# A change to a kernel

A Trainium2 kernel in raw Bass. Each change is traced through the code before it is run; then its result is given, and at the end why.

## The inputs

From the reference program:

~~~python
D_MODEL = 1024
BATCH = 1
SEQ = 1024
DEPTH = 2
DEC_BATCH = 8
DEC_SEQ = 8
PAST_LEN = 2048
PAGE_SIZE = 128
N_EVEN = (DEPTH + 1) // 2
N_ODD = DEPTH // 2
HEAD_DIM = 64
NSA_HEADS = 8
NSA_KV_HEADS = 2
NSA_GROUP = NSA_HEADS // NSA_KV_HEADS
CMP_BLOCK = 64
SEL_BLOCK = CMP_BLOCK
CMP_HIDDEN = 64
SEL_TOPK = 16
NSA_WINDOW = 512
SEL_FORCE = 1.0e4
SSM_HEADS = 8
SSM_HEAD_DIM = 64
SSM_D_INNER = SSM_HEADS * SSM_HEAD_DIM
SSM_GROUPS = 2
SSM_STATE = 128
SSM_CONV = 4
SSM_CHUNK = 128
SSM_CONV_DIM = SSM_D_INNER + 2 * SSM_GROUPS * SSM_STATE
SWA_HEADS = 16
SWA_KV_HEADS = 2
SWA_GROUP = SWA_HEADS // SWA_KV_HEADS
SWA_WINDOW = 128
FFN_HIDDEN = -(-8 * D_MODEL // (3 * 256)) * 256
Q_BLK = 128
RMS_EPS = 1e-6
NSA_WIDTH = NSA_HEADS * HEAD_DIM
NSA_KV_WIDTH = 2 * NSA_KV_HEADS * HEAD_DIM
EVEN_SPLITS = (NSA_WIDTH, NSA_KV_WIDTH, NSA_KV_WIDTH, NSA_KV_WIDTH, 3 * NSA_HEADS, SSM_D_INNER, SSM_CONV_DIM, SSM_HEADS)
EVEN_PROJ = sum(EVEN_SPLITS)
F32 = jnp.float32
~~~

The reference program's inputs, by name, type and shape:

~~~text
x_prompt: float32 [1, 1024, 1024]
x_sample: float32 [8, 8, 1024]
cache_nsa_cmp_kv: float32 [1, 160, 128, 2, 2, 64]
cache_nsa_slc_kv: float32 [1, 160, 128, 2, 2, 64]
state_nsa_win_kv: float32 [1, 8, 512, 2, 2, 64]
state_ssm: float32 [1, 8, 8, 64, 128]
state_ssm_conv: float32 [1, 8, 3, 1024]
state_swa_kv: float32 [1, 8, 128, 2, 2, 64]
page_table: int32 [8, 16]
norm_mix: float32 [2, 1024]
norm_ffn: float32 [2, 1024]
norm_final: float32 [1024]
w_in_even: float32 [1, 1024, 2848]
w_out_even: float32 [1, 1024, 1024]
cmp_pe_k: float32 [1, 64, 64]
cmp_w1_k: float32 [1, 64, 64, 64]
cmp_w2_k: float32 [1, 64, 64]
cmp_pe_v: float32 [1, 64, 64]
cmp_w1_v: float32 [1, 64, 64, 64]
cmp_w2_v: float32 [1, 64, 64]
ssm_conv_w: float32 [1, 4, 1024]
ssm_conv_b: float32 [1, 1024]
ssm_dt_bias: float32 [1, 8]
ssm_a_log: float32 [1, 8]
ssm_d: float32 [1, 8]
ssm_norm: float32 [1, 512]
w_in_odd: float32 [1, 1024, 1280]
w_out_odd: float32 [1, 1024, 1024]
swa_sinks: float32 [1, 16]
w_gate_up: float32 [2, 1024, 5632]
w_down: float32 [2, 2816, 1024]
~~~

## The kernel

This version passes the check below. Parts that the changes do not touch are left out, as marked.

~~~python
from contextlib import ExitStack
import numpy as np
import concourse.bass as bass
from concourse import mybir
F32 = mybir.dt.float32
F32R = mybir.dt.float32r
I32 = mybir.dt.int32
ALU = mybir.AluOpType
ACT = mybir.ActivationFunctionType
AX_X = mybir.AxisListType.X
P = 128
HALF = 64
D_MODEL = 1024
KC = D_MODEL // P
SEQ = 1024
NB = 8
DL = 8
TS = NB * DL
T = SEQ + TS
# ... lines 20 to 25 left out
HD = 64
G = 2
# ... lines 28 to 66 left out
def constants():
# ... lines 68 to 71 left out
    s0, s1 = slopes(G * R0), slopes(G * R1)
# ... lines 73 to 95 left out
    dn = t[:, None, None] - (j % DL)[None, None]
# ... lines 97 to 107 left out
    dn = t[:, None, None] - (j % DL)[None, None]
# ... lines 109 to 135 left out
        self.engine, self.sem, self.n = engine, sem, 0
# ... lines 137 to 140 left out
def build(nc, d, const):
    ctx = ExitStack()
    with ctx:
# ... lines 144 to 146 left out
        def sem(name):
            if name not in sems:
                sems[name] = ctx.enter_context(nc.semaphore(name))
            return sems[name]
        x0, h0, kv0, q0, z0, b0, w0 = 0, 8704, 17408, 24536, 28888, 33240, 42160
# ... lines 152 to 165 left out
        def at(start, *shape, parts=P):
            size = int(np.prod(shape))
            v = arena[0:parts, start:start + size]
            if len(shape) == 2:
                v = v.rearrange("p (a b) -> p a b", a=shape[0])
            if len(shape) == 3:
                v = v.rearrange("p (a b c) -> p a b c", a=shape[0], b=shape[1])
            if len(shape) == 4:
                v = v.rearrange("p (a b c e) -> p a b c e", a=shape[0], b=shape[1], c=shape[2])
            return v
# ... lines 176 to 189 left out
        ident = sb("ident", [P, P])
# ... lines 191 to 208 left out
        small = sb("small", [P, 64])
        ps = ctx.enter_context(nc.psum_tensor("ps", [P, 8, 512], F32))
# ... lines 211 to 318 left out
        CONV_W, CONV_B = 44, 76
# ... lines 320 to 333 left out
        cst = sqr[:].rearrange("p a b -> p (a b)")
# ... lines 335 to 364 left out
        def load(e, name, after=None):
# ... lines 366 to 380 left out
        def setup_dve(dve, E):
# ... lines 382 to 384 left out
            nc.vector.tensor_copy(sinkx.rearrange("p (h t) -> p h t", t=DL),
                                  row24[0:1, 0:16].unsqueeze(2).to_broadcast([1, 16, DL])).then_inc(sem("sinkx_set"), 1)
# ... lines 387 to 507 left out
        def norm_act(act, E, N):
# ... lines 509 to 514 left out
            nc.scalar.activation(rs_flat, rs_flat, ACT.Exp, scale=-0.5).then_inc(sem("norm_rstd"), 1)
            if N["split"]:
                for c in range(N["n"]):
                    act.wait_ge(sem("norm_raw"), E.after("norm_raw") + 1)
                    nc.scalar.copy(h_hi[c][:], h_raw[:, c]).then_inc(sem("norm_hi"), 1)
        def norm_dve(dve, E, N):
            v = nc.vector
            for c in range(1, N["n"], 2):
                dve.wait_ge(sem("norm_sq"), E.after("norm_sq", 2) + 2)
                v.tensor_tensor(N["sq"](c), N["sq"](c), N["sq"](c - 1), ALU.add).then_inc(sem("norm_pair"), 1)
# ... lines 525 to 628 left out
        def prep_act(act, E):
# ... lines 630 to 634 left out
            nc.scalar.activation(hv[1], hv[1], ACT.Exp, scale=-1.0).then_inc(sem("exp_dt"), 1)
        def prep_dve(dve, E):
# ... lines 637 to 660 left out
            v.tensor_tensor_scan(acum, hv[5], hv[0], 0.0, ALU.mult, ALU.add).then_inc(sem("dt_done"), 1)
# ... lines 662 to 696 left out
        def conv_act(act, E):
            act.wait_ge(sem("conv_stored"), 32)
            for c in range(XC):
                for out, taps in conv_taps(c):
                    i = nc.scalar.activation(out, taps[0], ACT.Identity, scale=cols[:, CONV_W + c:CONV_W + c + 1],
                                             bias=cols[:, CONV_B + c:CONV_B + c + 1])
# ... lines 703 to 723 left out
        def ssm_pe(pe, E):
            loaded(pe, "ssm_in")
            for c in range(NT):
# ... lines 727 to 730 left out
                for j in range(4):
                    nc.tensor.transpose(ps[0:n, 0, j * P:(j + 1) * P], xc[:, j, t], ident[:])
                for g in range(G):
                    nc.tensor.transpose(ps[0:n, 1, g * P:(g + 1) * P], xc[:, 4 + g, t], ident[:])
                    nc.tensor.matmul(ps[0:n, 2, g * P:g * P + n], xc[:, 4 + g, t], xc[:, 6 + g, t], start=True, stop=True)
                if c == PT:
                    nc.tensor.matmul(ps[0:TS, 1, 256:264], last_tok, dtok[0:TS, PT, 8:16], start=True, stop=True)
                    for h in range(SH):
                        j = h // 2
                        nc.tensor.matmul(ps[h % 2 * HD:(h % 2 + 1) * HD, 1, 272 + 8 * j:280 + 8 * j],
                                         ident[0:SH, h:h + 1].to_broadcast([SH, HD]),
                                         acum[:, SEQ + DL - 1:T:DL], start=True, stop=True)
                for h in range(SH):
                    mm = nc.tensor.matmul(ps[:, 3 + h // 4, (h % 4) * n:(h % 4 + 1) * n],
                                          ident[0:SH, h:h + 1].to_broadcast([SH, P]), acum[:, t], start=True, stop=True)
# ... lines 746 to 759 left out
                if c == PT - 1:
                    pe.wait_ge(sem("ssm_post_out"), PT)
                    for j in range(4):
                        mm = nc.tensor.transpose(ps[:, 5, j * P:(j + 1) * P], m_st[:, 2 * j:2 * j + 2], ident[:])
# ... lines 764 to 769 left out
            for b in range(NB + 1):
                if b < NB:
                    for j in range(4):
                        mm = nc.tensor.transpose(ps[:, 5 + 2 * (b % 2), j * P:(j + 1) * P], s0_in[:, b, j], ident[:])
# ... lines 774 to 790 left out
        def ssm_dve(dve, E):
            v, ch = nc.vector, E.chain
            loaded(dve, "ssm_in")
            for c in range(NT):
# ... lines 795 to 798 left out
                v.tensor_tensor(m_xdt[0:n], ps[0:n, 0].rearrange("p (h e) -> p h e", h=SH),
                                dtok[0:n, c, 0:8].unsqueeze(2).to_broadcast([n, SH, HD]), ALU.mult)
                if c == PT:
                    v.tensor_tensor(small[0:n, 0:8], ps[0:n, 1, 256:264], dtok[0:n, c, 8:16], ALU.subtract)
                v.tensor_tensor(m_cb[0:n, :, 0:n], ps[0:n, 2, 0:256].rearrange("p (g t) -> p g t", g=G)[:, :, 0:n],
                                (causal if c < PT else causal8).unsqueeze(1).to_broadcast([n, G, n]), ALU.mult)
                for g in range(G):
                    ac = ps[0:n, 3 + g, 0:4 * n].rearrange("p (h t) -> p h t", h=4)
                    dt = dtok[0:n, c, 8 + 4 * g:12 + 4 * g]
                    if c < PT:
                        v.tensor_tensor(small[0:n, 4 * g:4 * g + 4], ac[:, :, n - 1], dt, ALU.subtract)
                    i = v.tensor_tensor(m_seg[0:n, 4 * g:4 * g + 4, 0:n], ac, dt.unsqueeze(2).to_broadcast([n, 4, n]),
# ... lines 811 to 815 left out
                v.tensor_tensor(m_xw[0:n], m_xdt[0:n], small[0:n, 0:8].unsqueeze(2).to_broadcast([n, SH, HD]), ALU.mult)
                if c < PT:
                    ch(v.tensor_copy(small[:, 16:24], m_eac[:, :, n - 1]))
                for g in range(G):
                    e = m_eac[:, 4 * g:4 * g + 4, 0:n]
                    v.tensor_tensor(e, e, xc[:, 6 + g, t].unsqueeze(1).to_broadcast([P, 4, n]), ALU.mult)
                dve.wait_ge(sem("ssm_l"), c + 1)
                for g in range(G):
                    e = m_seg[0:n, 4 * g:4 * g + 4, 0:n]
                    i = v.tensor_tensor(e, e, m_cb[0:n, g, 0:n].unsqueeze(1).to_broadcast([n, 4, n]), ALU.mult)
# ... lines 826 to 831 left out
                else:
                    ch(v.tensor_tensor(m_st[:], m_st[:], small[:, 16:24].unsqueeze(2).to_broadcast([P, SH, HD]), ALU.mult))
                    v.tensor_tensor(m_st[:], m_st[:], ps[:, 5].rearrange("p (h e) -> p h e", h=SH), ALU.add)
                y = m_xdt[:].rearrange("p h e -> p (h e)").rearrange("p (j t) -> p j t", j=4)
                for j in range(4):
                    i = v.scalar_tensor_tensor(out=y[:, j], in0=xc[:, j, t], scalar=d_col[:, j:j + 1],
                                               in1=ps[:, 6, j * P:(j + 1) * P], op0=ALU.mult, op1=ALU.add)
# ... lines 839 to 843 left out
            t = slice(SEQ, T)
            dve.wait_ge(sem("s0t_used"), NB)
            y = m_cb[:].rearrange("p g t -> p (g t)").rearrange("p (j t) -> p j t", j=4)
            for j in range(4):
                i = v.scalar_tensor_tensor(out=y[:, j], in0=xc[:, j, t], scalar=d_col[:, j:j + 1],
                                           in1=ps[:, 6, j * TS:(j + 1) * TS], op0=ALU.mult, op1=ALU.add)
            ch(i)
            v.tensor_tensor(zT[:, :, t], zT[:, :, t], y, ALU.mult)
            for g in range(G):
                i = v.tensor_tensor(m_bd[g], m_bt[0:TS, g].unsqueeze(1).to_broadcast([TS, NB, SN]),
                                    own_seq.unsqueeze(2).to_broadcast([TS, NB, SN]), ALU.mult)
            i.then_inc(sem("bd_ready"), 1)
            for j in range(4):
                dve.wait_ge(sem("s_new_mm"), j + 1)
                for b in range(NB):
                    i = v.scalar_tensor_tensor(out=s0_in[:, b, j], in0=s0_in[:, b, j],
                                               scalar=small[:, 32 + 8 * j + b:33 + 8 * j + b],
                                               in1=ps[:, 2 * (j % 2) + b // 4, (b % 4) * SN:(b % 4 + 1) * SN],
                                               op0=ALU.mult, op1=ALU.add)
                i.then_inc(sem("s_new"), 1)
        def ssm_act(act, E):
            for c in range(NT):
                n = tile_n(c)
                act.wait_ge(sem("ssm_seg"), c + 1)
                if c == PT:
                    nc.scalar.activation(small[:, 32:64], ps[:, 1, 272:304], ACT.Exp)
                nc.scalar.copy(m_bt[0:n], ps[0:n, 1, 0:256].rearrange("p (g e) -> p g e", g=G))
                for g in range(G):
                    i = nc.scalar.activation(m_eac[:, 4 * g:4 * g + 4, 0:n],
                                             ps[:, 3 + g, 0:4 * n].rearrange("p (h t) -> p h t", h=4), ACT.Exp)
                i.then_inc(sem("ssm_act"), 1)
                nc.scalar.activation(small[0:n, 0:8], small[0:n, 0:8], ACT.Exp).then_inc(sem("ssm_de"), 1)
                act.wait_ge(sem("ssm_min"), c + 1)
                nc.scalar.activation(m_seg[0:n, :, 0:n], m_seg[0:n, :, 0:n], ACT.Exp).then_inc(sem("ssm_l"), 1)
            act.wait_ge(sem("ssm_fin_stored"), 16)
            for b in range(NB):
# ... lines 880 to 882 left out
                nc.scalar.copy(s0t, ps[:, 5 + 2 * (b % 2)]).then_inc(sem("s0t_ready"), 1)
# ... lines 884 to 900 left out
        hid_p = small[:, 0:32].rearrange("p (k n) -> p k n", k=2)
        kcp, vcp = cst[:, 0:PCB], cst[:, 128:256]
        cm, cden = cst[:, 256:320], cst[:, 320:384]
# ... lines 904 to 913 left out
        def cmp_pe(pe, E):
# ... lines 915 to 931 left out
            nc.tensor.transpose(ps[:, 3, 0:P], vcp, ident[:]).then_inc(sem("cmp_mm"), 1)
# ... lines 933 to 941 left out
            for i in range(PT):
                mm = nc.tensor.transpose(ps[:, 6 + i // 4, (i % 4) * P:(i % 4 + 1) * P], sc[:, i], ident[:])
            mm.then_inc(sem("cmp_mm"), 1)
        def cmp_act(act, E):
            for kv in range(2):
                act.wait_ge(sem("w1c_used"), kv + 1)
                nc.scalar.activation(hid_p[:, kv], ps[:, kv, 0:PT * G], ACT.Gelu_apprx_tanh, bias=peb[:, kv:kv + 1])\
                    .then_inc(sem("hid_p"), 1)
            act.wait_ge(sem("cmp_s"), 1)
            nc.scalar.activation(sc, sc, ACT.Exp).then_inc(sem("cmp_e"), 1)
        def cmp_dve(dve, E):
# ... lines 953 to 961 left out
            v.tensor_tensor(vbd, ps[:, 3, 0:P].unsqueeze(1).to_broadcast([P, R0, P]), cmp_diag, ALU.mult)
            dve.wait_ge(sem("cmp_mm"), 3)
            for g in range(G):
                s5, b5 = (x.rearrange("p i (r g n) -> p i r g n", r=R0, g=G)[:, :, :, g] for x in (sc, bias_cmp))
                i = v.tensor_tensor(s5, ps[:, 4 + g].rearrange("p (i r n) -> p i r n", i=PT, r=R0), b5, ALU.add)
# ... lines 967 to 970 left out
            v.tensor_tensor(s3, s3, cm.unsqueeze(2).to_broadcast([P, 64, PCB]), ALU.subtract).then_inc(sem("cmp_s"), 1)
            dve.wait_ge(sem("cmp_e"), 1)
            ch(v.tensor_reduce(cden, s3, AX_X, ALU.add))
            ch(v.tensor_scalar(cden, cden, 1e-30, None, ALU.max))
            ch(v.reciprocal(cden, cden))
# ... lines 976 to 979 left out
            v.tensor_tensor(s3, s3, cden.unsqueeze(2).to_broadcast([P, 64, PCB]), ALU.mult).then_inc(sem("cmp_p"), 1)
# ... lines 981 to 983 left out
        kS, kW = at(h0, 1, T)[:, 0], at(h0 + T, 1, T)[:, 0]
        bias_s = at(h0 + 2 * T, G, SEQ)
        bias_w = at(h0 + 2 * T + 2048, G, WIN0 + P)
        sp3 = [at(h0 + 2 * T + 3328 + k * 1024, 1, 1024)[:, 0] for k in range(3)]
# ... lines 988 to 991 left out
        negm, den8, scal = small[:, 0:4], small[:, 8:16], small[:, 16:24]
        loads["bias_in"] = [(bias_s, const["bias_slc"]), (bias_w, const["bias_win"])]
        UNITS = [(r, i, g, br) for r in range(R0) for i in range(PT) for g in range(G) for br in range(2)]
# ... lines 995 to 1004 left out
        def attn_pe(pe, E):
            for k, (dst0, col) in enumerate(((0, 256), (3, 512))):
                for i in range(NT):
                    n = tile_n(i)
                    mm = nc.tensor.transpose(ps[:, dst0 + i // 4, (i % 4) * P:(i % 4) * P + n],
                                             kvt[0:n, i, col:col + P], ident[0:n, 0:n])
# ... lines 1011 to 1013 left out
            n_units = len(UNITS)
            for step in range(n_units + 5):
                if step < n_units:
# ... lines 1017 to 1028 left out
                if 2 <= step < n_units + 2:
                    u = step - 2
                    pe.wait_ge(sem("at_exp"), u + 1)
                    for k in range(first_group[u], first_group[u + 1]):
# ... lines 1033 to 1035 left out
                        for b in range(n):
                            mm = nc.tensor.transpose(ps[:, 4 + k % 2, b * P:(b + 1) * P],
                                                     sp3[u % 3][:, (j + b) * P:(j + b + 1) * P], ident[:])
                        mm.then_inc(sem("at_tr"), 1)
                if 3 <= step < n_units + 3:
# ... lines 1041 to 1056 left out
                if step >= 8 and step % 4 == 0:
                    ri = step // 4 - 2
                    pe.wait_ge(sem("at_o"), ri + 1)
                    nc.tensor.transpose(ps[:, 6 + ri % 2, 384:512], ob[ri % 2].rearrange("p g e -> p (g e)"), ident[:])\
                        .then_inc(sem("at_ot"), 1)
        def copy_groups(e, copy, u, which):
            for k in range(first_group[u], first_group[u + 1]):
                _, j, n = groups[k]
                if k % 2 == which:
# ... lines 1066 to 1068 left out
                    copy(pt2[u % 2][:, j:j + n], ps[:, 4 + k % 2, 0:n * P].rearrange("p (j t) -> p j t", j=n))\
                        .then_inc(sem(f"at_copied{which}"), 1)
        def attn_dve(dve, E):
            v, ch = nc.vector, E.chain
            dve.wait_ge(sem("kt_tr"), 1)
            v.tensor_copy(kS[:], ps[:, 0:3].rearrange("p b c -> p (b c)")[:, 0:T]).then_inc(sem("kt_s"), 1)
            loaded(dve, "bias_in")
            n_units = len(UNITS)
            def finish(ri):
# ... lines 1078 to 1080 left out
                ch(v.reciprocal(scal[:, s:s + 4], den8[:, s:s + 4]))
# ... lines 1082 to 1088 left out
                for br in range(2):
                    for g in range(G):
                        k = g * 2 + br
                        ins = v.scalar_tensor_tensor(out=o[:, g], in0=bank[:, k * HD:(k + 1) * HD],
                                                     scalar=scal[:, s + k:s + k + 1], in1=o[:, g],
                                                     op0=ALU.mult, op1=ALU.add)
# ... lines 1095 to 1097 left out
            for step in range(n_units + 5):
                if step < n_units:
# ... lines 1100 to 1105 left out
                    bias = (bias_s, bias_w)[br]
# ... lines 1107 to 1111 left out
                    v.tensor_tensor_reduce(sp3[u % 3][:, 0:n],
                                           ps[:, 2 * (u % 2):2 * (u % 2) + 2].rearrange("p b c -> p (b c)")[:, 0:n],
                                           bias[:, g, bias.shape[2] - n:], -1.0, -NEG, ALU.add, ALU.min,
                                           negm[:, u % 4:u % 4 + 1]).then_inc(sem("at_scored"), 1)
                if 2 <= step < n_units + 2:
                    copy_groups(dve, v.tensor_copy, step - 2, 0)
                if step >= 7 and step % 4 == 3 and step // 4 - 1 < n_units // 4:
# ... lines 1119 to 1126 left out
        def attn_act(act, E):
            act.wait_ge(sem("kt_tr"), 2)
            nc.scalar.copy(kW, ps[:, 3:6].rearrange("p b c -> p (b c)")[:, 0:T]).then_inc(sem("kt_w"), 1)
            n_units = len(UNITS)
            def out(ri):
                r, i = UNITS[4 * ri][:2]
                act.wait_ge(sem("at_ot"), ri + 1)
                nc.scalar.copy(oN[:, r, toks(i)], ps[:, 6 + ri % 2, 384:512]).then_inc(sem("at_oT"), 1)
            for step in range(n_units + 5):
                if step < n_units:
# ... lines 1137 to 1142 left out
                    nc.scalar.activation(sp3[u % 3][:, 0:n], sp3[u % 3][:, 0:n], ACT.Exp, scale=-1.0,
                                         bias=negm[:, u % 4:u % 4 + 1], accum_out=den8[:, s:s + 1])\
                        .then_inc(sem("at_exp"), 1)
                if 2 <= step < n_units + 2:
                    copy_groups(act, nc.scalar.copy, step - 2, 1)
                if step >= 9 and step % 4 == 1:
                    out(step // 4 - 2)
            out(n_units // 4 - 1)
# ... lines 1151 to 1153 left out
        kts, ktw = at(kv0, NPAGE, P), at(kv0 + 2048, 4, P)
        rw = [at(kv0 + 2560 + s * 1024, 4, 256) for s in range(2)]
        dec_cmp, dec_blk = at(kv0 + 4608, 1, NCB)[:, 0], at(kv0 + 4640, 1, NCB)[:, 0]
        dec_off, dec_new = at(kv0 + 4672, 1, BLK)[:, 0], at(kv0 + 4736, NB // 2, TS)
        over, tok_rows = at(kv0 + 4992, 1, P)[:, 0], at(kv0 + 5120, NB // 2, P, parts=TS)
        pick, dec_win = at(kv0 + 5632, 1, 24)[:, 0], at(kv0 + 5656, 1, WIN0)[:, 0]
        pts, ptw = at(q0, NPAGE, P), at(q0 + 2048, 4, P)
        dw = at(q0 + 2560, 1, WIN0 + TS)[:, 0]
        earlier = at(q0 + 3136, 1, NCB * NCB)[:, 0]
        imp, selb = at(q0 + 4160, NB // 2, NCB), at(after_s, NB // 2, NCB + 1)
# ... lines 1164 to 1193 left out
        def dec_pe(pe, E):
# ... lines 1195 to 1214 left out
            for bp in range(NB // 2):
                for b2 in range(2):
# ... lines 1217 to 1219 left out
                    for j in range(5):
                        bank = group(k)
                        k += 1
                        for i in range(4):
                            src = rs[b][:, 4 * j + i, 0:P] if j < 4 else rw[b2][:, i, 0:P]
                            mm = nc.tensor.transpose(bank[:, i * P:(i + 1) * P], src, ident[:])
# ... lines 1226 to 1240 left out
                for j in range(6):
                    bank = group(k)
                    k += 1
                    if j < 5:
                        for i in range(4):
                            src = ds[:, 8 * j + 2 * i:8 * j + 2 * i + 2].rearrange("p a b -> p (a b)") if j < 4 \
                                else dw[:, i * P:(i + 1) * P]
                            mm = nc.tensor.transpose(bank[:, i * P:(i + 1) * P], src, ident[:])
                    else:
                        nc.tensor.transpose(bank[0:TS, 0:P], ds[:, NCB], ident[:])
                        nc.tensor.transpose(bank[0:TS, P:2 * P], dw[:, WIN0:], ident[:])
                        mm = nc.tensor.transpose(bank[0:NCB, 2 * P:3 * P], pc[:, bp], ident[:])
# ... lines 1253 to 1266 left out
        def dec_copies(e, copy, which, kinds, bp, b=None):
            for k, (kind, gp, gb, j) in enumerate(dgroups):
# ... lines 1269 to 1277 left out
                if kind == "k":
                    i = copy(kts[:, 4 * j:4 * j + 4], b4)
                elif kind == "kw":
                    i = copy(ktw, b4)
                elif kind == "p":
                    i = copy(pts[:, 4 * j:4 * j + 4], b4)
                elif kind == "pw":
                    i = copy(ptw, b4)
                else:
                    copy(ptx[:, 0:2], b4[0:TS, 0:2])
                    i = copy(ptx[0:NCB, 2], bank[0:NCB, 2 * P:3 * P])
                i.then_inc(sem(f"dt_cp{which}"), 1)
        def dec_act(act, E):
            act.wait_ge(sem("dt_cs"), 1)
            nc.scalar.activation(pc, pc, ACT.Exp).then_inc(sem("dt_ce"), 1)
            for bp in range(NB // 2):
                dec_copies(act, nc.scalar.copy, 1, ("k", "kw"), bp)
                act.wait_ge(sem("dt_ms"), bp + 1)
                nc.scalar.activation(ds, ds, ACT.Exp, scale=-1.0, bias=small[:, 0:1], accum_out=small[:, 2:3])
                act.wait_ge(sem("dt_mw"), bp + 1)
                nc.scalar.activation(dw, dw, ACT.Exp, bias=small[:, 1:2], accum_out=small[:, 3:4])\
                    .then_inc(sem("dt_e"), 1)
                dec_copies(act, nc.scalar.copy, 1, ("p", "pw", "px"), bp)
        def dec_dve(dve, E):
# ... lines 1302 to 1304 left out
            m4, d4 = small[:, 8:12], small[:, 12:16]
            gp = ra.rearrange("p a b -> p (a b)")[:, 0:96].rearrange("p (b n) -> p b n", b=4)
            ch(v.tensor_tensor(gp, ps[:, 1, 0:96].rearrange("p (b n) -> p b n", b=4),
                               pick.unsqueeze(1).to_broadcast([P, 4, 24]), ALU.mult))
            ch(v.tensor_reduce(grow, gp.rearrange("p b (h k) -> p b k h", k=3), AX_X, ALU.add))
            ch(v.tensor_tensor(pc, ps[:, 0, 0:P].rearrange("p (b n) -> p b n", b=4),
                               dec_cmp.unsqueeze(1).to_broadcast([P, 4, NCB]), ALU.add))
            ch(v.tensor_reduce(m4, pc, AX_X, ALU.max))
            v.tensor_tensor(pc, pc, m4.unsqueeze(2).to_broadcast([P, 4, NCB]), ALU.subtract).then_inc(sem("dt_cs"), 1)
            dve.wait_ge(sem("dt_ce"), 1)
            ch(v.tensor_reduce(d4, pc, AX_X, ALU.add))
            ch(v.reciprocal(d4, d4))
            v.tensor_tensor(pc, pc, d4.unsqueeze(2).to_broadcast([P, 4, NCB]), ALU.mult).then_inc(sem("dt_pc"), 1)
            dve.wait_ge(sem("dt_c"), 2)
            ch(v.tensor_copy(imp, ps[:, 2, 0:P].rearrange("p (b n) -> p b n", b=4)))
            for bp in range(NB // 2):
                other = imp[:, bp].unsqueeze(1).to_broadcast([P, NCB, NCB])
                this = imp[:, bp].unsqueeze(2).to_broadcast([P, NCB, NCB])
# ... lines 1323 to 1325 left out
                ch(v.tensor_tensor(ra, ra, rb, ALU.add))
                ch(v.tensor_reduce(selb[:, bp, 0:NCB], ra, AX_X, ALU.add))
            s = selb[:, :, 0:NCB]
            ch(v.tensor_scalar(s, s, TOPK - 1.5, -NEG, ALU.is_lt, ALU.mult))
            ch(v.tensor_scalar(s, s, NEG, None, ALU.add))
            v.tensor_tensor(s, s, dec_blk.unsqueeze(1).to_broadcast([P, 4, NCB]), ALU.add)
            v.memset(selb[:, :, NCB:], 0.0)
            ch(v.tensor_tensor(pc, pc, grow[:, :, 0:1].to_broadcast([P, 4, NCB]), ALU.mult))
            v.tensor_copy(small[:, 16:17], small[:, 8:9]).then_inc(sem("dt_sel"), 1)
            for bp in range(NB // 2):
                dec_copies(dve, v.tensor_copy, 0, ("k", "kw"), bp)
                dve.wait_ge(sem("dt_qk"), 2 * bp + 2)
                v.tensor_tensor(ds[:, 0:NCB], ps[:, 0:4].rearrange("p a (b c) -> p (a b) c", c=BLK),
                                dec_off.unsqueeze(1).to_broadcast([P, NCB, BLK]), ALU.add)
                v.tensor_tensor(ds[:, NCB], ps[:, 5, 0:TS], dec_new[:, bp], ALU.add)
                v.tensor_tensor(dw[:, 0:WIN0], ps[:, 4], dec_win, ALU.add)
                ch(v.tensor_tensor(dw[:, WIN0:], ps[:, 5, TS:2 * TS], dec_new[:, bp], ALU.add))
                v.tensor_tensor_reduce(ds, ds, selb[:, bp].unsqueeze(2).to_broadcast([P, NCB + 1, BLK]), -1.0, -NEG,
                                       ALU.add, ALU.min, small[:, 0:1]).then_inc(sem("dt_ms"), 1)
                ch(v.tensor_reduce(small[:, 1:2], dw, AX_X, ALU.max))
                v.tensor_scalar(small[:, 1:2], small[:, 1:2], -1.0, None, ALU.mult).then_inc(sem("dt_mw"), 1)
                dve.wait_ge(sem("dt_e"), bp + 1)
                ch(v.reciprocal(small[:, 4:6], small[:, 2:4]))
                ch(v.tensor_tensor(small[:, 4:6], small[:, 4:6], grow[:, bp, 1:3], ALU.mult))
                v.tensor_scalar(ds, ds, small[:, 4:5], None, ALU.mult)
                v.tensor_scalar(dw, dw, small[:, 5:6], None, ALU.mult).then_inc(sem("dt_p"), 1)
# ... lines 1352 to 1368 left out
        def residual_dve(dve, E):
            for u in range(KC):
                E.unit_wait(u % 2)
                for j, (a, b) in enumerate(SPLIT):
                    i = nc.vector.tensor_tensor(xT[:, u, a:b], xT[:, u, a:b], ps[:, 3 * (u % 2) + j, 0:b - a], ALU.add)
# ... lines 1374 to 1421 left out
        def ffn_act(act, E):
            for f, e in FGROUPS:
                for k in range(f, e):
# ... lines 1425 to 1430 left out
                    nc.scalar.copy(a_hi[k - f][:], a_raw[:, k - f]).then_inc(sem("hidden_hi"), 1)
# ... lines 1432 to 1438 left out
                    dve.wait_ge(unit_free[0], E.seen[0])
                    h = a_raw[:, k - f]
                    for j, (a, b) in enumerate(SPLIT):
                        i = v.tensor_tensor(h[:, a:b], h[:, a:b], ps[:, 3 + j, 0:b - a], ALU.mult)
                    i.then_inc(unit_free[1], 1)
                    dve.wait_ge(sem("hidden_hi"), E.after("hidden") + 1)
                    v.tensor_tensor(a_lo[k - f][:], h, f32(a_hi[k - f][:]), ALU.subtract).then_inc(sem("hidden_split"), 1)
                residual_dve(dve, E)
        oT1 = xc
        def proj1_pe(pe, E):
            token_major_pe(pe, E, [256])
            for rp in range(4):
                w = E.next_panel()
                for s in range(2):
                    mm = dense_unit(pe, E, s, range(KC), lambda n: w[:, n, s * P:(s + 1) * P], lambda k: hT[:, k])
                    mm.then_inc(unit_ready[s], 1)
                E.free_panel(unit_ready[1], E.seen[1])
        def proj1_out(E, ns, which, scaled, copy):
            token_major_out(E, ns, copy, which, [256], kvt1)
            for r in range(R1):
                if r % 2 != which:
                    E.pass_unit(r % 2)
                    continue
                E.unit_wait(which)
                for j, (a, b) in enumerate(SPLIT):
# ... lines 1464 to 1477 stand in the diff
                mm = nc.tensor.transpose(ps[:, i // 4, (i % 4) * P:(i % 4) * P + n], kvt1[0:n, i, 0:P], ident[0:n, 0:n])
# ... lines 1479 to 1485 stand in the diff
                        pe.wait_ge(sem("sw_scored"), step - 1)
                    for k in range(4):
                        i, g = 2 * i2 + k // 2, k % 2
                        half = slice(g * HD, (g + 1) * HD)
                        o = P if i == 0 else 0
                        c = (k // 2) * 2 * P
                        mm = nc.tensor.matmul(ps[:, 2 * (step % 2) + g, c + o:c + 2 * P],
# ... lines 1493 to 1500 stand in the diff
                        if u:
                            pe.wait_ge(sem(f"sw_copied{ii}"), u)
                        for k in range(4):
                            g, j = k // 2, k % 2
# ... lines 1505 to 1514 stand in the diff
                    if u >= 2:
                        pe.wait_ge(sem("sw_oT"), u - 1)
                    for k in range(4):
                        i, g = 2 * i2 + k // 2, k % 2
                        js = (1,) if i == 0 else (0, 1)
                        for j in js:
                            mm = nc.tensor.matmul(ps[:, 6 + u % 2, k * HD:(k + 1) * HD], pt1[u % 2][:, (k // 2) * 4 + g * 2 + j],
# ... lines 1522 to 1529 stand in the diff
                                                 o1[u % 2][:, 2 * ii:2 * ii + 2].rearrange("p g e -> p (g e)"), ident[:])
                    mm.then_inc(sem("sw_ot"), 1)
        def swa_copy(e, copy, u, ii):
            e.wait_ge(sem("sw_tr"), 2 * u + ii + 1)
            if u >= 2:
                e.wait_ge(sem("sw_pv"), u - 1)
            src = ps[:, 4 + ii].rearrange("p (k t) -> p k t", k=4)
            dst = pt1[u % 2][:, 4 * ii:4 * ii + 4]
            if U1[u][1] == 0 and ii == 0:
                src, dst = src[:, 1::2], dst[:, 1::2]
            copy(dst, src).then_inc(sem(f"sw_copied{ii}"), 1)
        def swa_dve(dve, E):
            v, ch = nc.vector, E.chain
            dve.wait_ge(sem("kt1_tr"), 1)
# ... lines 1544 to 1557 stand in the diff
                    if i2:
                        i = v.tensor_tensor(s4, b4, bias.unsqueeze(2).to_broadcast([P, 2, 2, 2 * P]), ALU.add)
                    else:
                        v.memset(s4[:, :, 0, 0:P], NEG)
                        v.tensor_tensor(s4[:, :, 1], b4[:, :, 1], bias, ALU.add)
# ... lines 1563 to 1613 stand in the diff
        sd1 = at(kv0 + 4352, NB, WIN1 + TS)
        pd1, pn1 = at(z0, NB, P), at(z0 + 1024, NB, P, parts=TS)
        new1 = at(z0 + 2048, NB, TS)
        loads["dec1_in"] = [(raw1, d["state_swa_kv"][0].rearrange("b p a g e -> p b (a g e)")), (buf1, const["swa_buf"])]
        loads["new1_in"] = [(new1, const["swa_new"])]
        def swa_dec_pe(pe, E):
            loaded(pe, "dec1_in")
            for b in range(NB):
                mm = nc.tensor.transpose(ps[:, b // 4, (b % 4) * P:(b % 4 + 1) * P], raw1[:, b, 0:P], ident[:])
            mm.then_inc(sem("sd_mm"), 1)
            pe.wait_ge(sem("sd_k"), 1)
            for b in range(NB):
                nc.tensor.matmul(ps[:, 2 + b // 4, (b % 4) * P:(b % 4 + 1) * P], qbd1[:, b], kb1[:, b], start=True, stop=True)
                mm = nc.tensor.matmul(ps[:, 4, b * TS:(b + 1) * TS], qbd1[:, b], kT1[:, SEQ:], start=True, stop=True)
            mm.then_inc(sem("sd_mm"), 1)
            pe.wait_ge(sem("sd_p"), 1)
            for b in range(NB):
                nc.tensor.transpose(ps[:, 5 + b // 4, (b % 4) * P:(b % 4 + 1) * P], sd1[:, b, 0:P], ident[:])
                mm = nc.tensor.transpose(ps[0:TS, 7 * (1 - b // 4), (b % 4) * P:(b % 4 + 1) * P], sd1[:, b, P:], ident[:])
            mm.then_inc(sem("sd_mm"), 1)
            pe.wait_ge(sem("sd_pt"), 1)
            pe.wait_ge(sem("sd_pn"), 1)
            for b in range(NB):
                out = ps[:, 2 + b // 4, (b % 4) * P:(b % 4 + 1) * P]
                nc.tensor.matmul(out, raw1[:, b, P:], pd1[:, b], start=True, stop=False)
                mm = nc.tensor.matmul(out, kvt1[0:TS, PT, P:], pn1[:, b], start=False, stop=True)
            mm.then_inc(sem("sd_mm"), 1)
        def swa_dec_act(act, E):
            act.wait_ge(sem("sd_s"), 1)
            nc.scalar.activation(sd1, sd1, ACT.Exp)
            nc.scalar.activation(small[:, 8:16], small[:, 8:16], ACT.Exp).then_inc(sem("sd_e"), 1)
            act.wait_ge(sem("sd_mm"), 3)
            for k in range(2):
                i = nc.scalar.copy(pn1[:, 4 * k:4 * k + 4], ps[0:TS, 7 * (1 - k)].rearrange("p (b t) -> p b t", b=4))
            i.then_inc(sem("sd_pn"), 1)
        def swa_dec_dve(dve, E):
# ... lines 1650 to 1662 left out
            for k in range(2):
                v.tensor_tensor(sd1[:, 4 * k:4 * k + 4, 0:P], ps[:, 2 + k].rearrange("p (b t) -> p b t", b=4),
                                buf1.unsqueeze(1).to_broadcast([P, 4, P]), ALU.add)
            ch(v.tensor_tensor(sd1[:, :, P:], ps[:, 4].rearrange("p (b t) -> p b t", b=NB), new1, ALU.add))
            m, es, dn = small[:, 0:8], small[:, 8:16], small[:, 16:24]
            ch(v.tensor_reduce(m, sd1, AX_X, ALU.max))
            ch(v.tensor_scalar(m, m, sink_col[:], None, ALU.max))
            v.tensor_scalar(es, m, -1.0, sink_col[:], ALU.mult, ALU.add)
            v.tensor_tensor(sd1, sd1, m.unsqueeze(2).to_broadcast([P, NB, WIN1 + TS]), ALU.subtract)\
                .then_inc(sem("sd_s"), 1)
            dve.wait_ge(sem("sd_e"), 1)
            ch(v.tensor_reduce(dn, sd1, AX_X, ALU.add))
            ch(v.tensor_tensor(dn, dn, es, ALU.add))
            ch(v.reciprocal(dn, dn))
            v.tensor_tensor(sd1, sd1, dn.unsqueeze(2).to_broadcast([P, NB, WIN1 + TS]), ALU.mult).then_inc(sem("sd_p"), 1)
# ... lines 1678 to 1692 left out
        yo = [at(kv0 + s * D_MODEL, D_MODEL, 1)[:, :, 0] for s in range(2)]
        def store_pe(pe, E):
            for i in range(NT):
# ... lines 1696 to 1699 left out
                for c in range(KC):
                    if i == 0:
                        normed(pe, E, c)
                    mm = nc.tensor.transpose(ps[0:n, 2 * (i % 2) + c // 4, (c % 4) * P:(c % 4 + 1) * P],
                                             hT[:, c, toks(i)], ident[:])
                mm.then_inc(sem("y_tr"), 1)
        def store_copy(e, copy, which):
            for i in range(NT):
# ... lines 1708 to 1711 left out
                copy(yo[i % 2][0:n, which * 512:(which + 1) * 512], ps[0:n, 2 * (i % 2) + which])\
# ... lines 1713 to 1752 left out
        def _(act):
            E = Engine(act, nc.scalar, "act")
            body = {"setup": setup_act, "cache": cache_act, "load": load_act, "proj0": proj0_act, "prep": prep_act,
                    "conv": conv_act, "ssm": ssm_act, "cmp": cmp_act, "attn": attn_act, "dec": dec_act,
                    "ffn0": ffn_act, "ffn1": ffn_act, "swa": swa_act, "swa_dec": swa_dec_act,
                    "proj1": lambda e, E: proj1_out(E, nc.scalar, 0, nc.scalar.mul, nc.scalar.copy),
                    "store": lambda e, E: store_copy(e, nc.scalar.copy, 1)}
# ... lines 1760 to 1856 left out
~~~

## The check

Each version is built for the chip and then run in the instruction-level simulator with its race detector on. The run must end, and the outputs must be finite and agree with the reference within bounds. A version can fail by a data race, a semaphore race, a deadlock, NaN or inf, wrong values, a read of memory that it has not written, or a refusal by the build. The simulator fills memory that was never written with NaN and refuses most reads of bytes that still belong to an earlier tile.

## Change 1, to the kernel above

~~~diff
--- before.py
+++ after.py
@@ -1464,14 +1464,13 @@
                     i = scaled(qT1[:, r, a:b], ps[:, 3 * which + j, 0:b - a], HD ** -0.5)
                 i.then_inc(unit_free[which], 1)
         bias1 = at(z0, R1 * G, 2 * P)
-        s1 = [at(kv0 + 2304 + k * 1024, 4, 2 * P) for k in range(2)]
+        s1 = [at(s, 4, 2 * P) for s in (kv0 + 2304, kv0 + 3328, q0 + T + 2176)]
         pt1 = [at(kv0 + 4352 + k * 1024, 8, P) for k in range(2)]
         o1 = [at(kv0 + 6400 + k * 256, 4, HD) for k in range(2)]
         loads["bias1_in"] = [(bias1, const["bias_swa"])]
         U1 = [(r, i2) for r in range(R1) for i2 in range(PT // 2)]
-        neg1 = [small[:, 16 * k:16 * k + 4] for k in range(2)]
-        sink1 = [small[:, 16 * k + 4:16 * k + 8] for k in range(2)]
-        den1 = [small[:, 16 * k + 8:16 * k + 12] for k in range(2)]
+        neg1 = [small[:, 16 * k:16 * k + 4] for k in range(3)]
+        sink1 = [small[:, 16 * k + 4:16 * k + 8] for k in range(3)]
         def swa_pe(pe, E):
             for i in range(NT):
                 n = tile_n(i)
@@ -1479,7 +1478,7 @@
             mm.then_inc(sem("kt1_tr"), 1)
             pe.wait_ge(sem("kt1"), 1)
             n_units = len(U1)
-            for step in range(n_units + 4):
+            for step in range(n_units + 5):
                 if step < n_units:
                     r, i2 = U1[step]
                     if step >= 2:
@@ -1493,8 +1492,8 @@
                                               qT1[half, r, toks(i)], kT1[half, (i - 1) * P + o:(i + 1) * P],
                                               start=True, stop=True)
                     mm.then_inc(sem("sw_qk"), 1)
-                if 1 <= step < n_units + 1:
-                    u = step - 1
+                if 2 <= step < n_units + 2:
+                    u = step - 2
                     r, i2 = U1[u]
                     pe.wait_ge(sem("sw_exp"), u + 1)
                     for ii in range(2):
@@ -1505,10 +1504,10 @@
                             if i2 == 0 and ii == 0 and j == 0:
                                 continue
                             mm = nc.tensor.transpose(ps[:, 4 + ii, k * P:(k + 1) * P],
-                                                     s1[u % 2][:, 2 * g + ii, j * P:(j + 1) * P], ident[:])
+                                                     s1[u % 3][:, 2 * g + ii, j * P:(j + 1) * P], ident[:])
                         mm.then_inc(sem("sw_tr"), 1)
-                if 2 <= step < n_units + 2:
-                    u = step - 2
+                if 3 <= step < n_units + 3:
+                    u = step - 3
                     r, i2 = U1[u]
                     for ii in range(2):
                         pe.wait_ge(sem(f"sw_copied{ii}"), u + 1)
@@ -1522,8 +1521,8 @@
                                                   kvt1[:, i - 1 + j, P + g * HD:P + (g + 1) * HD],
                                                   start=j == js[0], stop=j == 1)
                     mm.then_inc(sem("sw_pv"), 1)
-                if 3 <= step < n_units + 3:
-                    u = step - 3
+                if 4 <= step:
+                    u = step - 4
                     pe.wait_ge(sem("sw_o"), u + 1)
                     for ii in range(2):
                         mm = nc.tensor.transpose(ps[:, 6 + u % 2, 256 + ii * P:256 + (ii + 1) * P],
@@ -1544,14 +1543,29 @@
             v.tensor_copy(kT1, ps[:, 0:3].rearrange("p b c -> p (b c)")[:, 0:T]).then_inc(sem("kt1"), 1)
             loaded(dve, "bias1_in")
             n_units = len(U1)
-            for step in range(n_units + 3):
+            for step in range(n_units + 4):
+                if 4 <= step:
+                    u = step - 4
+                    dve.wait_ge(sem("sw_pv"), u + 1)
+                    dve.wait_ge(sem("sw_den"), u + 1)
+                    dn = den6[u % 6]
+                    ch(v.tensor_tensor(dn[:, 0:4], dn[:, 0:4], dn[:, 4:8], ALU.add))
+                    ch(v.reciprocal(dn[:, 0:4], dn[:, 0:4]))
+                    if u >= 2:
+                        dve.wait_ge(sem("sw_ot"), u - 1)
+                    v.tensor_tensor(o1[u % 2].rearrange("p (i g) e -> p i g e", i=2),
+                                    ps[:, 6 + u % 2, 0:256].rearrange("p (i g e) -> p i g e", i=2, g=G),
+                                    dn[:, 0:4].rearrange("p (g i) -> p i g", g=G).unsqueeze(3)
+                                    .to_broadcast([P, 2, 2, HD]), ALU.mult).then_inc(sem("sw_o"), 1)
+                if 3 <= step < n_units + 3:
+                    swa_copy(dve, v.tensor_copy, step - 3, 0)
                 if step < n_units:
                     u = step
                     r, i2 = U1[u]
-                    s, bk = s1[u % 2], ps[:, 2 * (u % 2):2 * (u % 2) + 2]
+                    s, bk = s1[u % 3], ps[:, 2 * (u % 2):2 * (u % 2) + 2]
                     dve.wait_ge(sem("sw_qk"), u + 1)
-                    if u >= 2:
-                        dve.wait_ge(sem("sw_tr"), 2 * u - 2)
+                    if u >= 3:
+                        dve.wait_ge(sem("sw_tr"), 2 * u - 4)
                     bias = bias1[:, 2 * r:2 * r + 2]
                     s4 = s.rearrange("p (g i) c -> p g i c", g=2)
                     b4 = bk.rearrange("p g (i c) -> p g i c", i=2)
@@ -1563,51 +1577,36 @@
                         i = v.tensor_tensor(s4[:, :, 0, P:], b4[:, :, 0, P:], bias[:, :, P:], ALU.add)
                     i.then_inc(sem("sw_scored"), 1)
                     dve.wait_ge(sem("sw_scored"), u + 1)
-                    ng, sk = neg1[u % 2], sink1[u % 2]
+                    ng, sk = neg1[u % 3], sink1[u % 3]
                     ch(v.tensor_reduce(ng, s, AX_X, ALU.max))
                     sr = sinks[:, r].unsqueeze(2).to_broadcast([P, 2, 2])
                     g4 = ng.rearrange("p (g i) -> p g i", g=2)
                     ch(v.tensor_tensor(g4, g4, sr, ALU.max))
                     v.tensor_tensor(sk.rearrange("p (g i) -> p g i", g=2), sr, g4, ALU.subtract)
                     v.tensor_scalar(ng, ng, -1.0, None, ALU.mult).then_inc(sem("sw_m"), 1)
-                if 1 <= step < n_units + 1:
-                    swa_copy(dve, v.tensor_copy, step - 1, 0)
-                if 3 <= step < n_units + 3:
-                    u = step - 3
-                    dve.wait_ge(sem("sw_pv"), u + 1)
-                    dve.wait_ge(sem("sw_den"), u + 1)
-                    dn = den3[u % 3]
-                    ch(v.tensor_tensor(dn[:, 0:4], dn[:, 0:4], dn[:, 4:8], ALU.add))
-                    ch(v.reciprocal(dn[:, 0:4], dn[:, 0:4]))
-                    if u >= 2:
-                        dve.wait_ge(sem("sw_ot"), u - 1)
-                    v.tensor_tensor(o1[u % 2].rearrange("p (i g) e -> p i g e", i=2),
-                                    ps[:, 6 + u % 2, 0:256].rearrange("p (i g e) -> p i g e", i=2, g=G),
-                                    dn[:, 0:4].rearrange("p (g i) -> p i g", g=G).unsqueeze(3)
-                                    .to_broadcast([P, 2, 2, HD]), ALU.mult).then_inc(sem("sw_o"), 1)
-        den3 = [cst[:, 8 * k:8 * k + 8] for k in range(3)]
+        den6 = [cst[:, 8 * k:8 * k + 8] for k in range(6)]
         def swa_act(act, E):
             n_units = len(U1)
-            for step in range(n_units + 4):
-                if step < n_units:
-                    u = step
-                    act.wait_ge(sem("sw_m"), u + 1)
-                    if u >= 3:
-                        act.wait_ge(sem("sw_o"), u - 2)
-                    dn = den3[u % 3]
-                    nc.scalar.activation(dn[:, 4:8], sink1[u % 2], ACT.Exp).then_inc(sem("sw_den"), 1)
-                    for k in range(4):
-                        i = nc.scalar.activation(s1[u % 2][:, k], s1[u % 2][:, k], ACT.Exp,
-                                                 bias=neg1[u % 2][:, k:k + 1], accum_out=dn[:, k:k + 1])
-                    i.then_inc(sem("sw_exp"), 1)
-                if 1 <= step < n_units + 1:
-                    swa_copy(act, nc.scalar.copy, step - 1, 1)
-                if 4 <= step:
-                    u = step - 4
+            for step in range(n_units + 5):
+                if 3 <= step < n_units + 3:
+                    swa_copy(act, nc.scalar.copy, step - 3, 1)
+                if 5 <= step:
+                    u = step - 5
                     r, i2 = U1[u]
                     act.wait_ge(sem("sw_ot"), u + 1)
                     nc.scalar.copy(oT1[:, r, 256 * i2:256 * (i2 + 1)], ps[:, 6 + u % 2, 256:512])\
                         .then_inc(sem("sw_oT"), 1)
+                if step < n_units:
+                    u = step
+                    act.wait_ge(sem("sw_m"), u + 1)
+                    if u >= 6:
+                        act.wait_ge(sem("sw_o"), u - 5)
+                    dn = den6[u % 6]
+                    nc.scalar.activation(dn[:, 4:8], sink1[u % 3], ACT.Exp).then_inc(sem("sw_den"), 1)
+                    for k in range(4):
+                        i = nc.scalar.activation(s1[u % 3][:, k], s1[u % 3][:, k], ACT.Exp,
+                                                 bias=neg1[u % 3][:, k:k + 1], accum_out=dn[:, k:k + 1])
+                    i.then_inc(sem("sw_exp"), 1)
         raw1 = at(q0 + T, NB, 256)
         buf1 = at(q0 + T + 2048, 1, WIN1)[:, 0]
         qbd1, kb1 = at(kv0 + 2304, NB, P), at(kv0 + 3328, NB, P)
~~~

### Trace

1. The diff, hunk by hunk.
 - Buffers: `s1` goes from two slots to three, the third at `q0 + T + 2176`. `neg1` and `sink1` go to three slots in `small`. `den1` goes.
 - `swa_pe` loop: `range(n_units + 4)` becomes `range(n_units + 5)`.
 - `swa_pe` transposes: lag 1 becomes 2, reading `s1[u % 3]` and writing banks 4 and 5.
 - `swa_pe` PV: lag 2 becomes 3, into banks 6 and 7.
 - `swa_pe` output transpose: lag 3 becomes 4, and the guard `3 <= step < n_units + 3` becomes `4 <= step`.
 - `swa_dve`: `range(n_units + 4)`. The normalisation (lag 4) and copy 0 (lag 3) move ahead of the scoring. The `sw_tr` wait becomes `2 * u - 4` from u = 3.
 - `den3` becomes `den6` in `cst`.
 - `swa_act`: `range(n_units + 5)`. Copy 1 (lag 3) and the `sw_oT` copy (lag 5) come before the Exp. The `sw_o` wait becomes `u - 5` from u = 6.

2. Does the third score slot fit? q0 + T + 2176 = 24536 + 1088 + 2176 = 27800, and 4 × 256 = 1024 words end at 28824. `z0` is 28888, so `bias1` is clear. `raw1` covers q0+T to q0+T+2048 and `buf1` the next WIN1. With WIN1 = 128 (`sd1[:, b, 0:P]` is its old part) `buf1` ends at exactly q0+T+2176, so an early `dec1_in` load misses the slot. The places of `kT1` and `qT1` are left out, so an overlap with them cannot be checked here.

3. Do the small slots overlap? `neg1[2]` is `small[:, 32:36]` and `sink1[2]` is `small[:, 36:40]`, inside 64 columns. The three pairs sit at 0:8, 16:24 and 32:40. `den6` fills `cst[:, 0:48]`, and `cst` is indexed up to 384 elsewhere. `den6` is bound before the bodies run, just as `den3` was. The left-out lines do not show another live user of these columns.

4. Is score slot reuse ordered? Unit 3 writes `s1[0]` after `sw_tr >= 2*3 - 4 = 2`. Unit 0 increments `sw_tr` twice, once per ii, so both of its transposes have finished. For u = 20 the wait is 36 = 2 × 18, which covers units 0 to 17, and 17 % 3 = 20 % 3. For u = 31 it is 58 = 2 × 29, covering unit 28. Those transposes waited on `sw_exp`, so the Exps that read `neg1[u % 3]` have ended. The `sink1` Exp was issued before them on ScalarE, a strict FIFO queue, and its own `sw_den` increment is waited on by the normalisation. For the sink slot alone, DVE step u normalises unit u-4 before scoring u, which has seen `sw_den` only to u-3. The sink Exp of u-3 precedes its four Exps in the same queue, and the last of those is what `sw_exp` signals.

5. Are the PSUM banks kept apart?
 - QK of step s rewrites banks 2(s%2) and the next after `sw_scored >= s - 1`, which is unit s-2 scored.
 - The transposes of u rewrite bank 4+ii after `sw_copied{ii} >= u`, meaning unit u-1 was copied out.
 - PV of u into bank 6+u%2 waits `sw_oT >= u - 1`, so ScalarE has read unit u-2. The normalisation of u-2 came before its `sw_ot`.
 - The output transpose of u waits `sw_o >= u + 1`, after DVE has read the same bank.
 The skill page on PSUM wants such a bank kept to one engine at a time, and these four waits, together with the readers' own waits on `sw_qk`, `sw_tr`, `sw_pv` and `sw_ot`, do it.

6. Are `pt1`, `o1` and `den6` protected? `swa_copy` waits `sw_pv >= u - 1` from u = 2, which frees `pt1[u % 2]`. `o1[u % 2]` waits `sw_ot >= u - 1`. For `den6`, unit 6 waits `sw_o >= 1`, and unit 0's normalisation was the last reader of slot 0. Unit 31 waits 26, which covers unit 25, and 25 % 6 = 31 % 6. The order holds.

7. Can the start run? PE issues QK 0 and QK 1, then at step 2 QK 2 (`sw_scored >= 1`) and the transposes of 0 (`sw_exp >= 1`). DVE scores 0, 1 and 2 with no `sw_tr` wait. At step 3 DVE first copies unit 0 (`sw_tr >= 1`, from PE step 2), then scores 3. PE step 3 needs `sw_scored >= 2`, then `sw_exp >= 2`, then both copies of unit 0. ScalarE's Exps of 0 to 2 are ahead of its step 3 copy. DVE step 4 needs `sw_pv >= 1`, from PE step 3. PE step 4 ends waiting for `sw_o >= 1`, which DVE step 4 gives. ScalarE step 5 takes `sw_ot >= 1`.

8. A middle trip, step 20. PE does QK 20, transposes 18, PV 17 (needing `sw_oT >= 16`) and output transpose 16. ScalarE's output copy of unit 15 sits in its step 20, after copy 17, which needs `sw_tr >= 36`. PE transposed unit 17 at step 19, so nothing closes a cycle. DVE step 20 normalises 16 after `sw_pv >= 17`, from PE step 19.

9. The tail. `swa_pe` now reads `for step in range(n_units + 5)` with `if 4 <= step:` and no upper guard. `U1` has R1 × 4 units. With R1 = 8, n_units = 32 and the steps are 0 to 36. At step 35, u = 31 waits `sw_o >= 32`. At step 36, u = 32, one past the last unit. Does the builder stop there? The block takes no `U1[u]`: it uses only `u % 2` and `pe.wait_ge(sem("sw_o"), u + 1)`, so it emits a wait for 33.

10. Who could supply the 33rd `sw_o`? The only printed increment is in `swa_dve`, under `if 4 <= step` in `range(n_units + 4)`. Its steps end at 35, so u ends at 31 and the count stops at 32. ScalarE's `5 <= step` in `range(n_units + 5)` also ends at u = 31, and it only waits. The old PE guard `step < n_units + 3` kept the spare last trip empty. The new one has no such guard. The count disagrees for any R1: PE wants n_units + 1, DVE gives n_units.

11. What follows? PE stays at that wait after finishing unit 31's output transpose. DVE and ScalarE finish the phase, but the next phase needs PE: `swa_dec_pe` has to issue the transposes that raise `sd_mm`, and PE never reaches them. Every schedule meets this.

12. Weighing. The slot rotation, the bank waits and the added lags all close. The left-out owners of the arena around q0 leave a small doubt about a race at `s1[2]`. The certain fault is PE's extra trip at step n_units + 4, waiting for `sw_o` at n_units + 1. The forecast is a hang on TensorE at the end of the sliding-window attention.

Verdict before the run: it deadlocks (chance of passing: 3 in 100).

### Result

The version deadlocked.

~~~text
DeadlockException: Deadlock detected!
simulate(): machine quiescent with 14 timeline(s) still parked — deadlock:
  Core 0: PE is stuck at I-10896 (Matmult, kernel.py:1528): sw_o (Sem200) is 32 and must be >= 33. Everything found on this core that adds to it has run; DVE I-22127 (TensorTensor, kernel.py:1556) is the last in program order.
  Core 0: DVE is stuck at I-22130 (Memset, kernel.py:1650): stage_end (Sem100) is 55 and must be >= 56. PL I-22832 (Drain, just before kernel.py:1398) would add 1, but PL is stuck at it; 16 more instructions would add to it.
  Core 0: ACT is stuck at I-18712 (EventSemaphore, just before kernel.py:1642): stage_end (Sem100) is 55 and must be >= 56. PL I-22832 (Drain, just before kernel.p
~~~

## Trying a fix

Steps 9 to 11 of the trace found it: `PE is stuck` at `sw_o (Sem200) is 32 and must be >= 33` is the unguarded trip at step n_units + 4 = 36. The repair restores the upper guard beside `4 <= step`; `swa_dve` and `swa_act` already end at u = 31.

~~~diff
--- before.py
+++ after.py
@@ -1522,5 +1522,5 @@
                                                   start=j == js[0], stop=j == 1)
                     mm.then_inc(sem("sw_pv"), 1)
-                if 4 <= step:
+                if 4 <= step < n_units + 4:
                     u = step - 4
                     pe.wait_ge(sem("sw_o"), u + 1)
~~~

TensorE's output block now runs for u = 0 to 31, so its last wait is `sw_o >= 32`, which DVE supplies, and step 36 issues nothing. `sw_ot` also ends at 32. No buffer or other count moves. The remaining risk is something after this loop that the hang hid, such as wrong values caused by an overlap of `s1[2]` or the wider `small` and `cst` slots with data owned by left-out lines. That risk looks small. Chance of passing: 93 in 100.

The patched version passed the check.

The run confirms the guard: TensorE's output block now ends at u = 31, and the version passes the whole check, though the patched version was not run on a chip. It cures the fault, adds no order and gives up nothing of the change. Step 36 stays as an empty trip of `range(n_units + 5)`; shortening that range to `range(n_units + 4)` would be another place to mend. No hidden second fault showed.

## Why change 1 failed

The rule comes from the code: a wait for at least a count needs increments that add up to its threshold, so a block that waits for `u + 1` in trip u may run no more trips than the block that adds 1 in each of its trips, where nothing else adds to that semaphore. Before the change, `3 <= step < n_units + 3` kept the spare last trip of PE's loop empty for this block.

A chip would hang too (not run): nothing supplies the missing increment, and the Trainium skill's page on debugging hangs lists unsatisfiable semaphore waits as a usual cause.

The trace in hindsight. Step 9 and the count in step 10 decided it, and they hold: PE's block has one trip more than the DVE block that feeds it. Step 10's aside that ScalarE's block "only waits" is false: the block waits on `sw_ot`, copies and raises `sw_oT`. It adds nothing to `sw_o`, so the count stands.

Step 2 left the owners of the arena around `s1[2]` open and took WIN1 = 128; step 3 rested on left-out users of `small` and `cst`. The patched version keeps all these slots and passes, so the check finds no conflict there. Step 9 took R1 = 8, which the count in the message fits. Step 11 named `sd_mm` as what the next phase lacks; the message shows DVE and ACT parked earlier, at `stage_end`.

To carry over. When a software pipeline gains a stage and a block's upper guard is dropped, compute that block's last index from each engine's own loop range, and compare its last wait with the number of increments the producing engine's loop issues.
